# A change to a kernel

A Trainium2 kernel in raw Bass. Each change is traced through the code before it is run; then its result is given, and at the end why.

## The inputs

From the reference program:

~~~python
D_MODEL = 1024
BATCH = 1
SEQ = 128
DEPTH = 2
DEC_BATCH = 1
DEC_SEQ = 256
PAST_LEN = 128
GRID_W = 64
N_RG = (DEPTH + 1) // 2
N_GLA = DEPTH // 2
N_ADA = 6
EPS = 1e-6
D_RNN = D_MODEL
CONV_W = 4
CONV_LEFT = 2
RG_BLOCKS = 16
RG_BW = D_RNN // RG_BLOCKS
RG_C = 8.0
GLA_HEADS = 4
GLA_DK = D_MODEL // 2 // GLA_HEADS
GLA_DV = D_MODEL // GLA_HEADS
GLA_QK = GLA_HEADS * GLA_DK
GLA_V = GLA_HEADS * GLA_DV
GLA_RANK = 16
GLA_TAU = 16.0
GLA_CHUNK = 64
GLA_IN = 2 * GLA_QK + 2 * GLA_V + 2 * GLA_RANK
PEER_HEADS = 8
PEER_NKEYS = 128
PEER_N = PEER_NKEYS * PEER_NKEYS
PEER_DKEY = 256
PEER_HALF = PEER_DKEY // 2
PEER_TOPK = 16
PEER_BLOCK = 128
kernel_name = 'hybrid_rglru_gla_peer_diffusion_step'
~~~

The reference program's inputs, by name, type and shape:

~~~text
x_prompt: float32 [1, 128, 1024]
x_sample: float32 [1, 256, 1024]
state_rglru: float32 [1, 1, 2, 1024]
state_gla: float32 [1, 1, 2, 4, 128, 256]
c: float32 [1, 1024]
c_ctx: float32 [1024]
norm1_g: float32 [2, 1024]
norm2_g: float32 [2, 1024]
ada_w: float32 [2, 1024, 6144]
ada_b: float32 [2, 6144]
peer_wq: float32 [2, 1024, 2048]
peer_k1: float32 [2, 8, 128, 128]
peer_k2: float32 [2, 8, 128, 128]
peer_u: float32 [2, 16384, 1024]
peer_v: float32 [2, 16384, 1024]
rg_w_in: float32 [1, 1024, 2048]
rg_conv_w: float32 [1, 4, 1024]
rg_conv_b: float32 [1, 1024]
rg_wa: float32 [1, 2, 16, 64, 64]
rg_ba: float32 [1, 2, 1024]
rg_wi: float32 [1, 2, 16, 64, 64]
rg_bi: float32 [1, 2, 1024]
rg_lambda: float32 [1, 2, 1024]
rg_w_out: float32 [1, 1024, 1024]
gla_w_in: float32 [1, 1024, 3104]
gla_w_alpha: float32 [1, 2, 16, 512]
gla_b_alpha: float32 [1, 2, 512]
gla_norm_g: float32 [1, 1024]
gla_w_out: float32 [1, 1024, 1024]
final_norm_g: float32 [1024]
~~~

## The kernel

This version passes the check below. Parts that the changes do not touch are left out, as marked.

~~~python
from contextlib import ExitStack
import concourse.bass as bass
from concourse import mybir
P = 128
D = 1024
C = D // P
TP, TS = 128, 256
T = TP + TS
NT = T // P
DEPTH = 2
NMOD = 6
GRID_W = 64
# ... lines 13 to 21 left out
CH = 64
# ... lines 23 to 25 left out
PH, NK, TOPK = 8, 128, 16
NEXP = NK * NK
NB = NT * PH
RS, DS = 10, 8
HALF = P // 2
PARTS = [range(4 * i, 4 * i + 4) for i in range(4)]
NBLK = DEPTH * NB
# ... lines 33 to 57 left out
TURN = [SLOT[:k].count(SLOT[k]) for k in range(len(SEQ))]
BEFORE = [max([i for i in range(k) if SLOT[i] == SLOT[k]], default=None) for k in range(len(SEQ))]
LAST_IN = {slot: max(k for k in range(_more) if SLOT[k] == slot) for slot in (SLABS, SLABS + 1)}
WIDTH, TILES, FIRST = (TP, TS), (1, 2), (0, 1)
CHUNKS = ((((0,), (1,)), 2), (((0, 1, 2), (3, 2, 1)), 4))
BASE = (4 * PH, 4 * NB)
ITEMS = ([("wq0", h) for h in range(PH)] + [("gla0", j) for j in range(16)] + [("wq1", h) for h in range(PH)]
         + [("gla1", j) for j in range(16)] + [("wq2", h) for h in range(PH)])
ITEM_AT = {item: m for m, item in enumerate(ITEMS)}
# ... lines 67 to 73 stand in the diff
    at = {slot: [] for slot in range(1, 30)}
    at[1], at[3] = ["ss2"], ["z"]
    at[4], at[5] = ["la0", "la1", "la2", "la3"], ["la4", "la5", "la6", "la7"]
    for i, slot in enumerate(QK_SLOTS):
# ... lines 78 to 81 left out
    at[12] = ["kt3"] * s + at[12]
    at[12] += [f"att{i}" for i in range(TILES[s])]
# ... lines 84 to 86 left out
    at[14] = u[1] + two["g"][0]
    at[15] = two["o"][0] + two["g"][1]
    at[16] = u[2] + ["oss0"]
    at[17] = two["o"][1] + u[3]
    at[18] = ["oss1"] + two["g"][2] + two["o"][2]
    at[19] = two["g"][3] + two["o"][3] + ["oss2"]
    at[20] = ["oss3"]
# ... lines 94 to 103 stand in the diff
             "att_ev": 1, "u_mm": 16, "gla_state": 16, "o_mm": 8, "o_ev": 16, "oss_mm": 4, "o_sd": 4, "o_rstd": 4,
             "g_mm": 8, "g_ev": 8, "og_ready": 4, "out_mm": 8, "out_ev": 8, "rt_mm": 2, "rt_ev": 2}
def use_kind(name):
    return name.rstrip("0123456789.")
def done_after(s, n):
    kind = use_kind(USES[s][n])
    count = sum(use_kind(name) == kind for name in USES[s][:n + 1])
    return DONE_BY[kind], (2 * count if kind == "o" else count) + s * BY_PROMPT[DONE_BY[kind]]
IN_TWOS = ("la", "u", "g", "o", "out")
USES = [psum_uses(s) for s in range(2)]
# ... lines 114 to 126 left out
ROOMS = [rooms(s) for s in range(2)]
# ... lines 128 to 136 left out
        self.eng, self.sem, self.n = eng, sem, 0
# ... lines 138 to 145 left out
def build(nc, x_t, pos_t, vecs, ident_d, mask_d, iota_d, keys_t, ada_w, peer_wq, peer_uv, rg_w_in,
          rg_wa, rg_wi, rg_w_out, gla_w_in, gla_w_z, w_alpha, state_gla, gla_w_out, y_t, st_rg, st_gla):
    ctx = ExitStack()
    with ctx:
# ... lines 150 to 152 left out
        def sem(name):
            if name not in sems:
                sems[name] = ctx.enter_context(nc.semaphore(name))
            return sems[name]
# ... lines 157 to 161 left out
        keys = sb("keys", [P, 2 * PH * NK])
        vec = sb("vec", [P, V_END])
        ident = sb("ident", [P, P])
        ident2 = sb("ident2", [P, HALF])
        ones = sb("ones", [P, P])
        zrow = sb("zrow", [1, P])
        iota16 = sb("iota16", [P, TOPK])
        cond = sb("cond", [P, C, 2])
        mods_of = [sb(f"mods{i}", [P, NMOD * C, 2]) for i in range(DEPTH)]
        gs_of = [sb(f"gs{i}", [P, 2, C, 2]) for i in range(DEPTH)]
# ... lines 172 to 201 left out
        score = [slabs[:, 0:2 * PH * NK].rearrange("p (h f t k) -> p h f t k", h=PH, f=2, t=1),
                 slabs[:, 2 * PH * NK:6 * PH * NK].rearrange("p (h f t k) -> p h f t k", h=PH, f=2, t=2)]
# ... lines 204 to 210 left out
        hseg = [cols(area[:, 0:C * TP], TP), cols(area[:, C * TP:C * T], TS)]
        zT = [gap[0:2 * RANK, 0:n] for n in WIDTH]
        wz = gap[:, 256:512].rearrange("p (c n) -> p c n", c=C)
        xtok_of = [xtok[:, 0:D], xtok[:, D:3 * D]]
        wal = [xtok_of[0][0:2 * RANK, :], area[0:2 * RANK, 0:D]]
        s_room, p_room = slabs[:, 2 * PH * NK:6 * PH * NK], slabs[:, 0:2 * PH * NK]
        la = [area[:, C * TP:C * TP + 1024], xtok_of[1]]
# ... lines 218 to 223 left out
        kst_tok = [xtok_of[0].rearrange("p (d t f) -> p d t f", d=2, t=1),
# ... lines 225 to 236 left out
        cand, cand2 = small[:, 512:512 + TOPK * TOPK], sb("cand2", [P, TOPK * TOPK])
        v12 = sb("v12", [P, 2, TOPK])
        i12u = sb("i12u", [P, 2, TOPK], U32)
        i12 = sb("i12", [P, 2, TOPK])
        posu = sb("posu", [P, TOPK], U32)
        abu = sb("abu", [P, 2, TOPK], U32)
        ab = sb("ab", [P, 2, TOPK])
        onehot = small[:, 0:2 * TOPK * TOPK]
        e12 = sb("e12", [P, 2, TOPK])
        sc = [sb(f"sc{i}", [P, TOPK]) for i in range(4)]
# ... lines 247 to 249 left out
        ex = [sb(f"ex{i}", [P, TOPK]) for i in range(4)]
        idx = [sb(f"idx{i}", [P, TOPK], U32) for i in range(4)]
        dots = [sb(f"dots{i}", [P, TOPK]) for i in range(NT)]
        gelu = [sb(f"gelu{i}", [P, TOPK]) for i in range(NT)]
        wts = [sb(f"wts{i}", [P, TOPK]) for i in range(NT)]
        psum = ctx.enter_context(nc.psum_tensor("psum", [P, 8 * 512], F32))
        bank = [psum[:, i * 512:(i + 1) * 512] for i in range(8)]
        acc = [psum[:, i * D:(i + 1) * D] for i in range(2)]
        SUMS = {0: bank[4], 1: bank[4], 2: bank[0]}
        def use_bank(s, name):
            b, _, o = ROOMS[s][0][USE_AT[s][name]]
            return bank[b][:, o:512]
# ... lines 262 to 264 left out
        vec_in, const_in, x_in, pos_in, bd_in, mask_in = (
            sem(n) for n in ("vec_in", "const_in", "x_in", "pos_in", "bd_in", "mask_in"))
        keys_in, w_in = sem("keys_in"), [sem(f"w_in{i}") for i in range(2)]
        SEG = [(0, TP), (TP, T)]
# ... lines 269 to 275 stand in the diff
            layer, rest = divmod(b, NB)
            t, h = divmod(rest, PH)
            return layer, t, h
        block = ctx.enter_context(nc.Block())
        @block.sync
        def _(sp):
# ... lines 282 to 288 left out
            def stream(first, end):
                for k in range(first, end):
# ... lines 291 to 296 left out
            def wait_item(m):
# ... lines 298 to 301 left out
                elif j < 4:
                    sp.wait_ge(sem("qk_mm"), 2 * j + 2 + s * BY_PROMPT["qk_mm"])
                elif j < 8:
                    sp.wait_ge(sem("v_mm"), TILES[s] * (j - 3) + s * BY_PROMPT["v_mm"])
                elif j < 12:
                    sp.wait_ge(sem("g_mm"), 2 * (j - 8) + 2 + s * BY_PROMPT["g_mm"])
                else:
                    sp.wait_ge(sem("out_mm"), 2 * (j - 12) + 2 + s * BY_PROMPT["out_mm"])
# ... lines 310 to 314 left out
            for m, (kind, j) in enumerate(ITEMS):
                if m == 1:
                    sp.wait_ge(sem("rg_out_mm"), C)
                elif m >= 2:
# ... lines 319 to 327 left out
                elif kind in ("wq1", "wq2") and j == 1:
# ... lines 329 to 337 left out
        def _(pool):
            pool.memset(area[:, 0:4 * C * P], 0.0).then_inc(sem("bd_zero"), 1)
            pool.memset(ones[:, :], 1.0).then_inc(sem("ones_set"), 1)
            pool.memset(zrow[:, :], 0.0).then_inc(sem("ones_set"), 1)
            rows_of = peer_uv.rearrange("l n d -> (l n) d")
            pool.wait_ge(sem("h_ready"), 32)
            for b in range(NBLK):
                pool.wait_ge(sem("idx_ready"), b + 1)
                rows = idx[b % 4]
                for j in range(TOPK):
                    n = b * TOPK + j
# ... lines 349 to 354 left out
        def _(act):
# ... lines 356 to 363 left out
            act.dma_start(ident[:, :], ident_d).then_inc(const_in, 16)
# ... lines 365 to 374 left out
            def rows(group):
# ... lines 376 to 378 left out
                act.activation(ada_rows, bank[5 + group % 3], ACT.Copy).then_inc(sem("ada_rows"), 1)
# ... lines 380 to 430 left out
            def query(h, half, t0=0):
                act.wait_ge(sem("q_mm0"), 2 * h + half + 1)
                act.activation(qT[half][:, t0 * P:T], bank[6 + half][:, t0 * P:T], ACT.Copy).then_inc(sem("q_ev0"), 1)
# ... lines 434 to 444 left out
            def tile_sum(k):
                act.wait_ge(row_free, PH * (k + 1) * TOPK)
                act.wait_ge(sem("tile_mm"), k)
                if k in (0, NT):
                    act.wait_ge(sem("q_ev0" if k == 0 else "og_ready"), 2 * PH if k == 0 else 2 * HEADS)
                for i in range(2):
                    act.activation(total[:, i, :], acc[i], ACT.Copy).then_inc(sem("acc_ev"), 1)
            def gla(s):
                n, at, g0 = WIDTH[s], BASE[s], USE_AT[s]
                def gs(name):
                    return sem(name)
                def past(name):
                    return s * BY_PROMPT[name]
                def norm_squares(i):
                    for c in range(C):
                        if i == 3:
                            yield at + 23 + c // 2
                            act.wait_ge(gs("out_ev"), c + 1 + past("out_ev"))
# ... lines 463 to 468 left out
                def modulate_part(i):
                    part = i - 2
                    for c in range(C):
                        if c % 2 == 0:
                            act.wait_ge(gs("gxn_ready"), 4 * part + c // 2 + 1 + past("gxn_ready"))
                        act.activation(hseg[s][:, c, :], hseg[s][:, c, :], ACT.Identity,
                                       scale=gs_of[1][:, part, c, s:s + 1],
                                       bias=mods_of[1][:, 3 * part * C + c, s:s + 1]).then_inc(gs("gh_ready"), 1)
# ... lines 477 to 489 left out
                def initial(h):
                    if h < 2:
                        act.wait_ge(gs("kt_mm"), 2 * TILES[s] + past("kt_mm"))
                        if h == 0:
                            act.wait_ge(gs("att_mm"), TILES[s] + past("att_mm"))
# ... lines 495 to 498 left out
                def final(h):
                    act.wait_ge(gs("gla_state"), 4 * (h + 1) + past("gla_state"))
                    for d in range(2):
                        act.dma_start(st_gla[d, h], state[0][h % 2][:, d, 1, :]).then_inc(sem(f"st_gla_out{h % 2}"), 16)
                def gate(h):
                    for i in range(2):
# ... lines 505 to 507 left out
                        act.activation(silu_g[s][h % 2][:, i, :], use_bank(s, f"g{h}.{i}")[:, 0:n], ACT.Silu
                                       ).then_inc(gs("g_ev"), 1)
                def output(h):
                    for i in range(2):
# ... lines 512 to 514 left out
                        act.activation(osq[s][i], use_bank(s, f"o{h}.{i}")[:, 0:n], ACT.Square).then_inc(gs("o_ev"), 1)
                        act.activation(oT[s][:, 2 * h + i, :], use_bank(s, f"o{h}.{i}")[:, 0:n], ACT.Copy
                                       ).then_inc(gs("o_ev"), 1)
                def head_deviation(h):
# ... lines 519 to 521 left out
                    act.activation(sd[:, 0:n], use_bank(s, f"oss{h}")[:, 0:n], ACT.Sqrt, scale=1.0 / DV,
                                   bias=vec[:, V_EPS:V_EPS + 1]).then_inc(gs("o_sd"), 1)
                yield at + 1
                act.wait_ge(sem("added"), (1, 3)[s])
                if s:
                    act.wait_ge(sem("s_mm1"), 2 * PH)
# ... lines 528 to 537 left out
                act.activation(zT[s], use_bank(s, "z")[0:2 * RANK, 0:n], ACT.Copy).then_inc(gs("z_ev"), 1)
# ... lines 539 to 563 left out
                for d in range(2):
                    last = CH - 1 if d == 0 else 0
                    act.activation(gdec[:, d * HEADS * nc_:(d + 1) * HEADS * nc_],
                                   bc[s][:, d * HEADS * n:(d + 1) * HEADS * n].rearrange("p (n i) -> p n i", i=CH)[:, :, last],
# ... lines 568 to 571 left out
                for slot in range(9, 15):
                    yield at + slot
                    while done < HEADS * TILES[s] and V_SLOTS[s][done] < slot:
                        v_copy(done)
                        done += 1
                    if slot in (12, 13):
                        for i in ((0, 1, 2), (3,))[slot - 12] if s else ((0, 1), ())[slot - 12]:
                            act.wait_ge(gs("kt_mm"), i + 1 + past("kt_mm"))
                            act.activation(kst_tok[s][:, i // TILES[s], i % TILES[s], :], use_bank(s, f"kt{i}"), ACT.Copy
# ... lines 581 to 612 left out
                output(3)
                yield at + 21
                head_deviation(3)
                yield from norm_squares(3)
# ... lines 617 to 636 stand in the diff
                                       bank[6 + half][:, 0:n].rearrange("p (t k) -> p t k", k=NK), ACT.Copy
                                       ).then_inc(sem("s_ev" + q), 1)
            def beside():
                for s in range(2):
                    yield from gla(s)
                    yield from late_queries(s)
            def peer():
# ... lines 644 to 646 left out
                for g in range(6):
                    act.wait_ge(sem("xt_mm"), g + 1)
                    act.activation(xtok[:, g * 512:(g + 1) * 512], bank[4 + g % 2], ACT.Copy).then_inc(sem("xt_ev"), 1)
# ... lines 650 to 658 left out
                for b in range(NBLK):
                    r = b % NT
                    for i, part in enumerate(PARTS):
                        p = slice(part[0], part[-1] + 1)
                        step = len(PARTS) * b + i
# ... lines 664 to 669 stand in the diff
                            if n >= DS:
                                act.wait_ge(row_free, n - DS + 1)
                            act.activation(diag[j % DS][:, :], ident2[:, :], ACT.Copy,
                                           scale=wts[r][:, j:j + 1]).then_inc(sem("diag_ready"), 1)
                        if i in (1, 2) and b + 2 < PH:
                            query(b + 2, i - 1)
                        elif i == 3 and b + 2 < PH:
# ... lines 677 to 684 stand in the diff
                tile_sum(DEPTH * NT - 1)
            squares(0)
            deviation(0)
            rows(0)
            modulate(0)
            act.wait_ge(sem("xpad_zero"), 1)
            for n in range(C):
                act.wait_ge(sem("rg_in_mm"), n + 1)
                act.activation(xpad[:, n, PAD_L:PAD_L + TP], bank[n % 4][:, 0:TP], ACT.Copy)
                act.activation(xpad[:, n, S0 + PAD_L:S0 + PAD_L + TS], bank[n % 4][:, TP:T], ACT.Copy
                               ).then_inc(sem("rg_in_ev"), 1)
            rows(1)
            for d in range(2):
                if d == 1:
                    rows(2)
                for kind, dst, col in ((0, g_a[d], V_BA), (1, g_i[d], V_BI)):
                    for c in range(C):
                        n = (2 * d + kind) * C + c
                        act.wait_ge(sem("rg_gate_mm"), n + 1)
                        act.activation(dst[:, c, :], bank[n % 4][:, 0:WX], ACT.Sigmoid,
# ... lines 705 to 720 left out
            for n in range(C):
                act.wait_ge(sem("rg_in_mm"), C + n + 1)
                act.activation(gate_br[:, n, :], bank[n % 4][:, 0:T], ACT.Gelu_apprx_tanh
# ... lines 724 to 733 left out
        def _(pe):
# ... lines 735 to 737 left out
            def ada_slabs(n):
                nonlocal ada_at
                for four in range(ada_at, ada_at + n, 4):
                    group = four // 8
                    out = bank[5 + group % 3]
                    if four % 8 == 0:
                        if group >= 3:
                            pe.wait_ge(sem("ada_rows"), group - 2)
                        pe.matmul(out, zrow[0:1, :], zrow[0:1, 0:1].to_broadcast([1, 512]), start=True, stop=True,
                                  skip_group_check=True)
                    o = four // SLABS % 2 * SW
                    for c in range(C):
                        for a in range(four, four + 4):
# ... lines 751 to 753 left out
                            mm = pe.matmul(out[32 * s:32 * s + 2, o:o + SW], cond[:, c, :], slab[SLOT[k]][:, c, :],
                                           start=False, stop=(c == C - 1), skip_group_check=True)
# ... lines 756 to 758 left out
            def ada_columns(group):
# ... lines 760 to 765 left out
                for i in range(4):
                    mm = pe.transpose(bank[4][:, i * P:(i + 1) * P], ada_rows[:, i * P:(i + 1) * P], ident[:, :])
# ... lines 768 to 786 left out
            def routing():
                for g in range(6):
                    if g >= 2:
                        pe.wait_ge(sem("xt_ev"), g - 1)
                    for i in range(4):
                        mm = pe.transpose(bank[4 + g % 2][:, i * P:(i + 1) * P],
                                          hP[:, (g % 2) * 4 + i, (g // 2) * P:(g // 2 + 1) * P], ident[:, :])
# ... lines 794 to 798 left out
            def gla(s):
                n, at, nt = WIDTH[s], BASE[s], TILES[s]
                steps, ends = CHUNKS[s]
                taken = 0
                def gs(name):
                    return sem(name)
                def past(name):
                    return s * BY_PROMPT[name]
                def take(name):
                    nonlocal taken
                    assert USES[s][taken] == name, (name, USES[s][taken])
                    for user in ROOMS[s][1][taken]:
                        said, count = done_after(s, user)
                        pe.wait_ge(sem(said), count)
                    taken += 1
                    return use_bank(s, name)
                def sum_squares(i):
                    out = take(f"ss{i}")
                    for c in range(C):
                        pe.wait_ge(gs("gsq_ready"), C * (i - 2) + c + 1 + past("gsq_ready"))
                        mm = pe.matmul(out[:, 0:n], ones[:, :], hseg[s][:, c, :], start=(c == 0), stop=(c == C - 1))
                    mm.then_inc(gs("gss_ready"), 1)
                def columns(name, i, item, rhs, signal):
                    out, slab_ = take(name), wait_item(f"gla{s}", item)
# ... lines 823 to 826 left out
                def q_and_k(i):
                    columns(f"qk{i}", i, i // 2, hseg[s], gs("qk_mm"))
                def decay(i):
                    if i == 0:
                        pe.wait_ge(gs("z_ev"), 1 + past("z_ev"))
                    pe.matmul(take(f"la{i}")[:, 0:n], wal[s][:, i * P:(i + 1) * P], zT[s], start=True, stop=True
                              ).then_inc(gs("la_mm"), 1)
                def values(i):
                    h, t = divmod(i, nt)
                    out, slab_ = take(f"v{i}"), wait_item(f"gla{s}", 4 + h)
                    for c in range(C):
                        mm = pe.matmul(out[:, 0:SW], hseg[s][:, c, t * P:(t + 1) * P], slab_[:, c, :],
                                       start=(c == 0), stop=(c == C - 1))
                    mm.then_inc(gs("v_mm"), 1)
                def turn_keys(i):
                    d, t = divmod(i, nt)
                    out = take(f"kt{i}")
                    pe.wait_ge(gs("kst_ready"), d + 1 + past("kst_ready"))
                    for h in range(HEADS):
                        o = (d * HEADS + h) * n + t * P
                        mm = pe.transpose(out[:, h * P:(h + 1) * P], labs[s][:, o:o + P], ident[:, :])
                    mm.then_inc(gs("kt_mm"), 1)
                def attention(t):
                    out = take(f"att{t}")
# ... lines 851 to 859 left out
                def updates(h):
                    i = 0
                    if h == 0:
                        pe.wait_ge(gs("kt_ev"), 2 * nt + past("kt_ev"))
                    pe.wait_ge(gs("v_ev"), nt * (h + 1) + past("v_ev"))
                    order = (((0, 1), (1, 0)), ((0, 1, 2), (3, 2, 1)))[s]
                    for d in range(2):
                        for k in order[d]:
# ... lines 868 to 870 left out
                            pe.matmul(take(f"u{h}.{i}")[:, 0:DV], kst_tok[s][r:r + CH, d, k // 2, h * P:(h + 1) * P],
# ... lines 872 to 874 left out
                def gate(h):
                    for i in range(2):
                        columns(f"g{h}.{i}", i, 8 + h, hseg[s], gs("g_mm"))
                def outputs(h):
                    pe.wait_ge(gs("gla_state"), n_updates(s) * (h + 1) + past("gla_state"))
                    pe.wait_ge(gs("att_ev"), nt + past("att_ev"))
# ... lines 881 to 883 left out
                    for v2 in range(2):
                        out = take(f"o{h}.{v2}")
                        vs = slice(v2 * P, (v2 + 1) * P)
                        for t in range(nt):
                            terms = [(t * P, P, vtok[s][:, t, h * DV + v2 * P:h * DV + (v2 + 1) * P], att2[s][t][:, h, :])]
                            for k in (2 * t, 2 * t + 1):
                                for d in range(2):
# ... lines 891 to 893 left out
                                    elif k != d:
                                        terms.append((k * CH, CH, st[:, d, 0, vs], la[s][:, o:o + CH]))
                            for i, (o, width, l, r) in enumerate(terms):
                                mm = pe.matmul(out[:, o:o + width], l, r, start=(i == 0),
                                               stop=(i == len(terms) - 1), skip_group_check=True)
                        mm.then_inc(gs("o_mm"), 1)
                def head_norm(h):
                    out = take(f"oss{h}")
                    pe.wait_ge(gs("o_ev"), 4 * h + 3 + past("o_ev"))
# ... lines 903 to 914 stand in the diff
                sum_squares(2)
                yield at + 3
                pe.wait_ge(sem("wz_in"), 32 * (s + 1))
                pe.wait_ge(gs("gh_ready"), C + past("gh_ready"))
                out = take("z")
                for c in range(C):
                    mm = pe.matmul(out[0:2 * RANK, 0:n], wz[:, c, :], hseg[s][:, c, :], start=(c == 0), stop=(c == C - 1))
                mm.then_inc(gs("z_mm"), 1)
                q_done = v_done = 0
                for slot in range(3, 14):
# ... lines 925 to 933 left out
                    while v_done < HEADS * nt and V_SLOTS[s][v_done] == slot:
# ... lines 935 to 939 left out
                    if slot == 12:
                        for t in range(nt):
# ... lines 942 to 965 left out
                for i in range(C):
                    yield at + 22 + i // 2
                    pe.wait_ge(gs("og_ready"), HEADS + past("og_ready"))
# ... lines 969 to 987 stand in the diff
                        pe.wait_ge(sem("s_ev" + q), 2 * h)
                    slab_ = wait_item("wq" + q, h)
                    for half in range(2):
                        for c in range(C):
# ... lines 992 to 997 stand in the diff
                        o = (2 * h + half) * NK
                        for t in range(TILES[s]):
# ... lines 1000 to 1005 stand in the diff
                    yield from late_queries(s)
            def peer():
                def first_tile(h):
                    slab_ = wait_item("wq0", h)
                    for half in range(2):
                        for c in range(C):
                            if h == 0:
                                pe.wait_ge(sem("h_ready"), 16 + c + 1)
                            mm = pe.matmul(bank[6 - 2 * h + half][:, 0:P], slab_[:, c, half * P:(half + 1) * P],
                                           hP[:, c, 0:P], start=(c == 0), stop=(c == C - 1))
                        mm.then_inc(sem("first_q_mm"), 1)
                def first_scores(h):
                    for half in range(2):
                        pe.wait_ge(sem("first_q_ev"), 2 * h + half + 1)
                        o = (2 * h + half) * NK
                        pe.matmul(bank[6 - 2 * h + half][:, 0:P], qT[half][:, h * P:(h + 1) * P], keys[:, o:o + NK],
                                  start=True, stop=True).then_inc(sem("first_s_mm"), 1)
                def queries(h, half, chunks=range(C), t0=0):
# ... lines 1024 to 1027 left out
                    for c in chunks:
                        mm = pe.matmul(bank[6 + half][:, t0 * P:T], slab_[:, c, half * P:(half + 1) * P],
# ... lines 1030 to 1032 left out
                def scores(h, half, t0=0):
                    pe.wait_ge(sem("q_ev0"), 2 * h + half + 1)
                    o = (2 * h + half) * NK
                    for t in range(t0, NT):
# ... lines 1037 to 1070 stand in the diff
                            mm = pe.matmul(bank[4 + c // 4][:, o:o + HALF], total[:, i, c * P:(c + 1) * P], ident2[:, :],
                                           start=True, stop=True, skip_group_check=True)
                    mm.then_inc(sem("tile_mm"), 1)
                pe.wait_ge(sem("sd_ready"), 2)
# ... lines 1075 to 1085 left out
                for h in range(2):
                    if h:
                        for half in range(2):
                            queries(1, half, t0=1)
# ... lines 1090 to 1096 stand in the diff
                    for j in (4 * i, 4 * i + 2):
                        pair(b * TOPK + j)
                        if b + 2 < PH:
                            if j < 8:
# ... lines 1101 to 1109 stand in the diff
            pe.wait_ge(sem("cond_ready"), 1)
            ada_slabs(4)
            for c in range(C):
                square_sum(0, c)
            ada_slabs(4)
            ada_columns(0)
            for n in range(C):
                if n >= 4:
                    pe.wait_ge(sem("rg_in_ev"), n - 3)
                project("rg_in", n, bank[n % 4][:, 0:T], hT, sem("rg_in_mm"),
# ... lines 1120 to 1123 left out
            for n in range(4 * C):
# ... lines 1125 to 1131 left out
                pe.matmul(bank[n % 4][:, 0:WX], bd[:, n // C, c, :], xr[:, c, :], start=True, stop=True
# ... lines 1133 to 1137 left out
            for n in range(C, 2 * C):
# ... lines 1139 to 1142 left out
                project("rg_in", n, bank[n % 4][:, 0:T], hT, sem("rg_in_mm"))
# ... lines 1144 to 1148 left out
            for n in range(C):
# ... lines 1150 to 1153 left out
                project("rg_out", n, bank[n % 4][:, 0:T], gate_br, sem("rg_out_mm"),
# ... lines 1155 to 1163 left out
        def _(dve):
# ... lines 1165 to 1185 left out
            def modulation(group):
# ... lines 1187 to 1189 left out
                for i in range(2):
                    m = group % 3 * 2 + i
                    b = vec[:, V_ADAB + layer * 48 + m * C:V_ADAB + layer * 48 + (m + 1) * C]
                    src = bank[4][:, i * SW:(i + 1) * SW].rearrange("p (f s x) -> p s f x", f=2, s=4)[:, :, :, 0:2]
                    ins = dve.tensor_tensor(mods[:, m * C:(m + 1) * C, :].rearrange("p (s f) x -> p s f x", f=2), src,
                                            b.rearrange("p (s f) -> p s f", f=2).unsqueeze(3).to_broadcast([P, 4, 2, 2]),
                                            ALU.add)
                ins.then_inc(sem("ada_mod"), 1)
                if group % 3 != 1:
# ... lines 1199 to 1201 left out
                    g = vec[:, col + layer * C:col + (layer + 1) * C].unsqueeze(2).to_broadcast([P, C, 2])
# ... lines 1203 to 1205 left out
            def norm(n):
# ... lines 1207 to 1211 left out
                for a, b, c, width in pieces:
                    if c == 0:
                        link(dve.reciprocal(rstd[:, a:b], sd[:, a:b]))
                    dve.tensor_tensor((xn, xn1)[n][:, c:c + width, a:b], xT[:, c:c + width, a:b],
                                      rstd[:, a:b].unsqueeze(1).to_broadcast([P, width, b - a]), ALU.mult
                                      ).then_inc(sem("xn_ready"), 1)
            def top16(two):
# ... lines 1219 to 1227 left out
                for m, (vals, room, v, i) in zip(second, two):
                    link.need(m)
                    last = link.mark(dve.max_index(i[:, 8:16], v[:, 8:16], room))
                return last
            def row_tops(b):
                layer, t, h = placed(b)
                s = min(t, 1)
                if layer == 0 and b >= 2:
                    dve.wait_ge(sem("s_ev0"), 2 * (min(b, PH - 1) + 1))
# ... lines 1237 to 1240 left out
            def choose(b):
# ... lines 1242 to 1260 left out
                if b >= 4:
                    dve.wait_ge(row_free, (b - 3) * TOPK)
# ... lines 1263 to 1276 left out
            def gla(s):
                n, at, nt = WIDTH[s], BASE[s], TILES[s]
# ... lines 1279 to 1281 left out
                def gs(name):
                    return sem(name)
                def past(name):
                    return s * BY_PROMPT[name]
# ... lines 1286 to 1309 left out
                def states(h):
# ... lines 1311 to 1320 left out
                    for d in range(2):
                        for i, k in enumerate(order[d]):
# ... lines 1323 to 1332 left out
                            ins.then_inc(gs("gla_state"), 1)
                            n_u += 1
                            dve.wait_ge(gs("gla_state"), n_u + past("gla_state"))
                def gated(h):
                    dve.wait_ge(gs("o_ev"), 4 * (h + 1) + past("o_ev"))
                    dve.wait_ge(gs("g_ev"), 2 * (h + 1) + past("g_ev"))
                    dve.wait_ge(gs("o_sd"), h + 1 + past("o_sd"))
# ... lines 1340 to 1364 left out
                for d in range(2):
                    b3 = bc[s][:, parts[d]].rearrange("p (n i) -> p n i", i=CH)
                    last = CH - 1 if d == 0 else 0
                    dve.tensor_tensor(labs[s][:, parts[d]].rearrange("p (n i) -> p n i", i=CH),
                                      b3[:, :, last:last + 1].to_broadcast([P, half // CH, CH]), b3, ALU.subtract
# ... lines 1370 to 1384 left out
                for t in range(nt):
                    link(dve.memset(att2[s][t], 0.0))
                yield at + 13
                for t in range(nt):
# ... lines 1389 to 1405 left out
                for c in range(C):
                    yield at + 23 + c // 2
                    dve.wait_ge(gs("out_mm"), (c | 1) + 1 + past("out_mm"))
                    out, gate = use_bank(s, f"out{c}")[:, 0:n], mods_of[1][:, 2 * C + c, s:s + 1]
# ... lines 1410 to 1413 left out
                    dve.scalar_tensor_tensor(x, out, gate, x, ALU.mult, ALU.add).then_inc(gs("out_ev"), 1)
                yield at + 28
                seg_norm(3)
            def beside():
                yield BASE[0] + 1
# ... lines 1419 to 1427 left out
            def peer():
                def dot(n):
                    b, j = divmod(n, TOPK)
                    layer, t, h = placed(b)
                    r = b % NT
                    if j == 0 and layer == 1 and h == 0 and t < 2:
                        dve.wait_ge(sem("rt_ev"), 2 * TILES[t] + t * BY_PROMPT["rt_ev"])
# ... lines 1435 to 1440 left out
                def weigh(step):
                    b, i = divmod(step, len(PARTS))
                    q, r = b % 4, b % NT
                    p = slice(4 * i, 4 * i + 4)
                    dve.wait_ge(sem("gelu_ready"), step + 1)
                    dve.tensor_tensor(wts[r][:, p], gelu[r][:, p], ex[q][:, p], ALU.mult).then_inc(sem("w_ready"), 1)
                slots = Slots(beside())
                def finish(step):
                    weigh(step)
                    at = divmod(step, len(PARTS))
                    if at in SELECT:
                        if at[1] == 3:
                            row_tops(SELECT[at])
                        choose(SELECT[at])
                    slots.run(step)
# ... lines 1456 to 1458 left out
                    choose(h)
                dve.wait_ge(sem("xt_ev"), 6)
                held = None
# ... lines 1462 to 1467 stand in the diff
                            finish(held)
                        if k == 2 and (b, i) in SELECT and i < 3:
                            row_tops(SELECT[b, i])
                    if i == 0:
                        dve.wait_ge(sem("exp_ready"), b + 1)
                        link(dve.reciprocal(rz[q][:, :], esum[q][:, :]))
                        if b >= 3:
                            dve.wait_ge(sem("diag_ready"), (b - 2) * TOPK)
                        link(dve.tensor_scalar(ex[q][:, :], ex[q][:, :], rz[q][:, 0:1], None, ALU.mult))
                    held = step
                    if (b, i) in SELECT and i == 3 or step == NSLOT - 1:
                        finish(step)
                        held = None
                add_tile(DEPTH * NT - 1)
            dve.wait_ge(const_in, 32)
            dve.tensor_tensor(ident2[:, :], ident[:, 0:HALF], ident[:, HALF:P], ALU.add).then_inc(sem("ident2_set"), 1)
# ... lines 1484 to 1528 left out
            for c in range(C):
# ... lines 1530 to 1532 left out
                for s_, (a, b) in enumerate(SEG):
                    ins = dve.scalar_tensor_tensor(xT[:, c, a:b], bank[c % 4][:, a:b], mods_of[0][:, 2 * C + c, s_:s_ + 1],
# ... lines 1535 to 1543 left out
def kernel(**inputs):
# ... lines 1545 to 1579 left out
    keys = np.ascontiguousarray(keys.transpose(4, 0, 1, 2, 3).reshape(P, DEPTH, 2 * PH * NK))
# ... lines 1581 to 1612 left out
~~~

## The check

Each version is built for the chip and then run in the instruction-level simulator with its race detector on. The run must end, and the outputs must be finite and agree with the reference within bounds. A version can fail by a data race, a semaphore race, a deadlock, NaN or inf, wrong values, a read of memory that it has not written, or a refusal by the build. The simulator fills memory that was never written with NaN and refuses most reads of bytes that still belong to an earlier tile.

## Change 1, to the kernel above

~~~diff
--- before.py
+++ after.py
@@ -67,7 +67,9 @@
 V_SLOTS = ((8, 9, 10, 11), (8, 9, 9, 10, 10, 11, 12, 13))
 QK_SLOTS = (3, 4, 5, 6, 6, 7, 7, 8)
 def query_slot(s, h):
-    return BASE[s] + (32 if s == 0 else 28 + (h == 0)) + 3 * h
+    if s == 0:
+        return BASE[s] + 32 + 3 * h
+    return BASE[s] + (28 + 2 * h if h < 2 else 32 + 3 * (h - 2))
 def n_updates(s):
     return 6 if s else 4
 def psum_uses(s):
@@ -94,10 +96,9 @@
     for n in range(C):
         at[22 + n // 2].append(f"out{n}")
     at[27] = ["ss3"]
-    at[29] = [f"rt{i}" for i in range(2 * TILES[s])]
     return [name for slot in sorted(at) for name in at[slot]]
 DONE_BY = {"ss": "gsd_ready", "z": "z_ev", "la": "la_ev", "qk": "qk_ev", "v": "v_ev", "kt": "kt_ev", "att": "att_ev",
-           "u": "gla_state", "o": "o_ev", "g": "g_ev", "oss": "o_sd", "out": "out_ev", "rt": "rt_ev"}
+           "u": "gla_state", "o": "o_ev", "g": "g_ev", "oss": "o_sd", "out": "out_ev"}
 BY_PROMPT = {"gsq_ready": 16, "gss_ready": 2, "gsd_ready": 2, "gxn_ready": 8, "gh_ready": 16, "qk_mm": 8, "qk_ev": 8,
              "la_mm": 8, "la_ev": 8, "la_ln": 1, "z_mm": 1, "z_ev": 1, "bc_ready": 2, "dd_ready": 2, "gla_e": 5,
              "kst_ready": 2, "kin_ready": 2, "qin_ready": 2, "v_mm": 4, "v_ev": 4, "kt_mm": 2, "kt_ev": 2, "att_mm": 1,
@@ -269,7 +270,7 @@
         SELECT = {(b, 1): b + 1 for b in list(range(1, PH)) + list(range(NB + PH + 2, NB + 2 * PH))}
         SELECT.update({(b, 1): b + 2 for b in list(range(PH, NB + PH - 2)) + list(range(NB + 2 * PH, NBLK - 2))})
         SELECT.update({(PH - 1, 2): PH + 1, (NB + 2 * PH - 1, 2): NB + 2 * PH + 1,
-                       (NB + PH - 1, 3): NB + PH, (NB + PH, 2): NB + PH + 1, (NB + PH + 1, 1): NB + PH + 2})
+                       (NB + PH - 1, 2): NB + PH, (NB + PH, 1): NB + PH + 1, (NB + PH + 1, 1): NB + PH + 2})
         def chosen(b):
             return [SELECT[b, i] for i in range(4) if (b, i) in SELECT]
         def placed(b):
@@ -617,20 +618,30 @@
                 yield at + 28
                 norm_rest(3)
                 modulate_part(3)
-                yield at + 30
-                for i in range(2 * TILES[s]):
-                    act.wait_ge(gs("rt_mm"), i + 1 + past("rt_mm"))
-                    act.activation(xtok_of[s][:, i * 512:(i + 1) * 512], use_bank(s, f"rt{i}"), ACT.Copy
-                                   ).then_inc(gs("rt_ev"), 1)
+                if s == 0:
+                    yield at + 30
+                    tokens_copy(s, 0)
+                    tokens_copy(s, 1)
+            def tokens_copy(s, i):
+                act.wait_ge(sem("rt_mm"), i + 1 + s * BY_PROMPT["rt_mm"])
+                act.activation(xtok_of[s][:, i * 512:(i + 1) * 512], bank[4 + i % 2], ACT.Copy).then_inc(sem("rt_ev"), 1)
             def late_queries(s):
                 n, q = WIDTH[s], str(s + 1)
                 for h in range(PH):
                     start = query_slot(s, h)
+                    if s and h == 1:
+                        yield start
+                        tokens_copy(s, 0)
+                        tokens_copy(s, 1)
                     yield start + 1
                     for half in range(2):
                         act.wait_ge(sem("q_mm" + q), 2 * h + half + 1)
                         act.activation(qT[half][:, 0:n], bank[6 + half][:, 0:n], ACT.Copy).then_inc(sem("q_ev" + q), 1)
-                    yield start + 2
+                    if s and h == 1:
+                        tokens_copy(s, 2)
+                        tokens_copy(s, 3)
+                    if h or not s:
+                        yield start + 2
                     for half in range(2):
                         act.wait_ge(sem("s_mm" + q), 2 * h + half + 1)
                         act.activation(score[s][:, h, half, :, :],
@@ -664,6 +675,8 @@
                         act.wait_ge(sem("dots_ready"), step + 1)
                         act.activation(gelu[r][:, p], dots[r][:, p], ACT.Gelu_apprx_tanh
                                        ).then_inc(sem("gelu_ready"), 1)
+                        if step % 32 == 0 and step:
+                            tile_sum(step // 32 - 1)
                         act.wait_ge(sem("w_ready"), step + 1)
                         for j in part:
                             n = b * TOPK + j
@@ -677,8 +690,6 @@
                             scores(b + 2, 0)
                         elif i == 0 and 0 < b and b + 1 < PH:
                             scores(b + 1, 1)
-                        if step % 32 == 0 and step:
-                            tile_sum(step // 32 - 1)
                         slots.run(step)
                     for n in chosen(b):
                         exps(n)
@@ -903,12 +914,6 @@
                     for i in range(2):
                         mm = pe.matmul(out[:, 0:n], ones[:, :], osq[s][i], start=(i == 0), stop=(i == 1))
                     mm.then_inc(gs("oss_mm"), 1)
-                def turn_tokens(i):
-                    t, half = divmod(i, 2)
-                    out = take(f"rt{i}")
-                    for k in range(4):
-                        mm = pe.transpose(out[:, k * P:(k + 1) * P], hseg[s][:, half * 4 + k, t * P:(t + 1) * P], ident[:, :])
-                    mm.then_inc(gs("rt_mm"), 1)
                 yield at + 1
                 pe.wait_ge(sem("added"), (1, 3)[s])
                 pe.wait_ge(sem("s_ev0" if s == 0 else "s_ev1"), 2 * PH)
@@ -969,19 +974,32 @@
                     columns(f"out{i}", i, 12 + i // 2, oT[s], gs("out_mm"))
                 yield at + 27
                 sum_squares(3)
-                yield at + 29
-                pe.wait_ge(gs("gh_ready"), 2 * C + past("gh_ready"))
-                for i in range(2 * nt):
-                    turn_tokens(i)
+                if s == 0:
+                    yield at + 29
+                    pe.wait_ge(gs("gh_ready"), 2 * C + past("gh_ready"))
+                    turn_tokens(s, 0)
+                    turn_tokens(s, 1)
+            def banks_free(s):
+                for last in ROOMS[s][2]:
+                    said, count = done_after(s, last)
+                    pe.wait_ge(sem(said), count)
+            def turn_tokens(s, i):
+                t, half = divmod(i, 2)
+                if i == 0:
+                    banks_free(s)
+                elif i >= 2:
+                    pe.wait_ge(sem("rt_ev"), i - 1 + s * BY_PROMPT["rt_ev"])
+                for k in range(4):
+                    mm = pe.transpose(bank[4 + i % 2][:, k * P:(k + 1) * P], hseg[s][:, half * 4 + k, t * P:(t + 1) * P],
+                                      ident[:, :])
+                mm.then_inc(sem("rt_mm"), 1)
             def late_queries(s):
                 n, q = WIDTH[s], str(s + 1)
                 for h in range(PH):
                     start = query_slot(s, h)
                     yield start
                     if h == 0:
-                        for last in ROOMS[s][2]:
-                            said, count = done_after(s, last)
-                            pe.wait_ge(sem(said), count)
+                        banks_free(s)
                         pe.wait_ge(keys_in, 16 * (s + 2))
                         pe.wait_ge(sem("gh_ready"), 2 * C + s * BY_PROMPT["gh_ready"])
                     else:
@@ -992,6 +1010,9 @@
                             mm = pe.matmul(bank[6 + half][:, 0:n], slab_[:, c, half * P:(half + 1) * P], hseg[s][:, c, :],
                                            start=(c == 0), stop=(c == C - 1))
                         mm.then_inc(sem("q_mm" + q), 1)
+                    if s and h == 1:
+                        turn_tokens(s, 2)
+                        turn_tokens(s, 3)
                     yield start + 1
                     for half in range(2):
                         pe.wait_ge(sem("q_ev" + q), 2 * h + half + 1)
@@ -1000,6 +1021,9 @@
                             mm = pe.matmul(bank[6 + half][:, t * P:(t + 1) * P], qT[half][:, t * P:(t + 1) * P],
                                            keys[:, o:o + NK], start=True, stop=True)
                         mm.then_inc(sem("s_mm" + q), 1)
+                    if s and h == 0:
+                        turn_tokens(s, 0)
+                        turn_tokens(s, 1)
             def beside():
                 for s in range(2):
                     yield from gla(s)
@@ -1037,34 +1061,30 @@
                         mm = pe.matmul(bank[6 + half][:, t * P:(t + 1) * P], qT[half][:, t * P:(t + 1) * P],
                                        keys[:, o:o + NK], start=True, stop=True)
                     mm.then_inc(sem("s_mm0"), 1)
-                def clear():
-                    for i in range(4):
-                        pe.matmul(bank[i], zrow[0:1, :], zrow[0:1, 0:1].to_broadcast([1, 512]), start=True, stop=True,
-                                  skip_group_check=True)
                 def pair(n):
                     for k in (0, 1):
                         pe.wait_ge(row_in[(n + k) % RS], 16 * ((n + k) // RS + 1))
                     pe.wait_ge(sem("diag_ready"), n + 2)
+                    first = n % (PH * TOPK) == 0
+                    if first and n:
+                        pe.wait_ge(sem("acc_ev"), 2 * (n // (PH * TOPK)))
                     for half in range(2):
                         for k, i in ((0, 0), (0, 1), (1, 0), (1, 1)):
                             a, o = HALF * i, HALF * (i ^ k)
                             mm = pe.matmul(acc[i][o:o + HALF, half * 512:(half + 1) * 512],
                                            diag[(n + k) % DS][a:a + HALF, :],
                                            row[(n + k) % RS][a:a + HALF, D + half * 512:D + (half + 1) * 512],
-                                           start=False, stop=True, skip_group_check=True)
+                                           start=first, stop=True, skip_group_check=True)
                             if half == 1 and i == 1:
                                 mm.then_inc(row_free, 1)
                 def turn(k):
                     pe.wait_ge(sem("acc_ev"), 2 * (k + 1))
-                    if k < DEPTH * NT - 1:
-                        clear()
                     if k > 0:
                         pe.wait_ge(sem("added"), k)
                     if k in (1, 3):
                         s = k // 2
-                        for last in ROOMS[s][2]:
-                            said, count = done_after(s, last)
-                            pe.wait_ge(sem(said), count)
+                        banks_free(s)
+                        pe.wait_ge(sem("rt_ev"), 2 * TILES[s] + s * BY_PROMPT["rt_ev"])
                     for c in range(C):
                         for i in range(2):
                             o = (c % 4) * P + HALF * i
@@ -1090,7 +1110,6 @@
                     for half in range(2):
                         scores(h, half, 1)
                 pe.wait_ge(sem("xt_ev"), 6)
-                clear()
                 slots = Slots(beside())
                 for step in range(NSLOT):
                     b, i = divmod(step, len(PARTS))
@@ -1101,9 +1120,10 @@
                                 queries(b + 2, j // 4, range(j % 4 * 2, j % 4 * 2 + 4))
                             elif j in (10, 14):
                                 scores(b + 2, j // 12)
-                    if step % 32 == 31:
-                        turn(step // 32)
+                    if step % 32 == 0 and step:
+                        turn(step // 32 - 1)
                     slots.run(step)
+                turn(DEPTH * NT - 1)
                 for c in range(C):
                     square_sum(2, c)
             pe.wait_ge(sem("ones_set"), 2)
@@ -1462,6 +1482,9 @@
                 for step in range(NSLOT):
                     b, i = divmod(step, len(PARTS))
                     q = b % 4
+                    if b == NB + PH and i == 0:
+                        finish(held)
+                        held = None
                     for k in range(4):
                         dot(4 * step + k)
                         if k == 0 and held is not None:
~~~

### Trace

1. The hunks in order.
   - `query_slot`: prompt 1 now starts at offsets 28, 30, 32, 35 and so on.
   - `psum_uses` and `DONE_BY` lose the `rt` uses.
   - `SELECT`: (31,2)→32 and (32,1)→33.
   - ACT: `tokens_copy` reads `bank[4 + i % 2]` and writes `xtok_of`. Prompt 0 keeps it at +30; prompt 1 moves it into `late_queries`. The h=0 score copy of prompt 1 loses its own slot. `tile_sum` moves ahead of the `w_ready` wait.
   - PE: `banks_free` only waits, and `turn_tokens` uses banks 4 and 5. `clear()` is gone, and `start=first` plus an `acc_ev` wait replace it. `turn` runs one step later and gains an `rt_ev` wait.
   - DVE: `finish(held)` runs before the first dot of step 128.

2. Slot numbers. `BASE` is (4·8, 4·24) = (32, 96). Prompt 1 queries start at 124, 126, 128, 131, up to 143 for h=7. PE yields 123 (`sum_squares(3)`), 124, 125, 126, 127, 128. ACT yields 124, 125, 126, 127, 128, 129. Both sequences ascend, so neither is forced to run an item behind a later one. The semaphores of prompt 1 are `q_mm2`, `q_ev2`, `s_mm2`, `s_ev2`, because `q = str(s + 1)`.

3. PSUM bookkeeping. PE no longer takes any `rt` name, and `psum_uses` no longer lists one, so the printed assertion in `take` still meets matching orders. `BY_PROMPT` keeps `"rt_mm": 2, "rt_ev": 2`, which the new code indexes. The body of `rooms` is left out; its third entry still names the last users, through `done_after`.

4. Does the new start flag zero too much? For acc[0] the pair writes partitions 0–63 (k=0), then 64–127 (k=1). For acc[1] the order is swapped. The Trainium skill's PSUM page says a starting matmul clears bits for its 2 KiB bank over only the 32-partition quadrants it writes. The two writes in a bank own separate quadrant pairs, and each covers all 512 columns. All eight regions are therefore overwritten at n = 0, 128, …, 640, and n = 2 onward adds. Nothing is left that `clear()` had supplied.

5. Is the old sum read before it is overwritten? Pair 128 waits for `acc_ev` ≥ 2, pair 384 for 6, pair 640 for 10. `tile_sum` adds two per tile, each after reading one `acc[i]`. At n=0 the `xt_ev` wait that stood before `clear()` remains, so losing `clear()` loses no wait. The final `square_sum(2, c)` into bank 0 follows `turn(5)`, which waits for `acc_ev` 12.

6. Does the moved `tile_sum` lock up? At step 32 PE waits for `diag_ready` 130, then `acc_ev` 2. ACT runs `tile_sum(0)` first, needing `row_free` 128, which the pairs of step 31 supply from diagonals already built. Only then does it wait for `w_ready` 33 and make the diagonals of step 32. Had `tile_sum` stayed after the diagonals, whose own `row_free` needs reach back at most eight rows, PE would still have been served; the move merely shortens its wait. At step 128, `tile_mm` ≥ 3 comes from `turn(2)` at step 96. The last trip, `tile_sum(5)` after the loop, meets `turn(5)` after the loop.

7. `turn` one step later. `turn(0)` runs at 32, and gla(0) starts at 33 with `added` ≥ 1. `turn(2)` runs at 96, and gla(1) starts at 97 with `added` ≥ 3. Some lines of DVE's `beside` that place the additions are left out. Under the former code `tile_sum(k)` itself stood after the diagonals, so an addition there already needed the weigh of the same step; the new turn needs that weigh and pairs of the same step. DVE weighs before `slots.run`, so no new backward wait appears.

8. Prompt 1, steps 124 to 128.
   - 124: PE waits for `gh_ready` 32. ACT modulates at 124, fed by DVE's `seg_norm(3)` in `finish(124)`. DVE first needs dot(500), whose ring slot was freed by row 490, used at step 122.
   - 125: ACT copies q and PE scores. PE then turns tokens 0 and 1 after `banks_free`, while ACT copies the scores, giving `s_ev2` = 2.
   - 126: PE projects h=1 after `s_ev2` 2. ACT copies tokens 0 and 1 (`rt_mm` 3, 4), giving `rt_ev` 3 and 4. `turn_tokens(1, 2)` waits for exactly 3, and the next for 4.
   - 127: ACT copies q, then tokens 2 and 3, giving `rt_ev` 6. PE scores h=1.
   
   No wait in this chain points to a later item on the same two queues.

9. Could DVE block ACT at 128? `dot(512)` waits for `rt_ev` 2·2+2 = 6. ACT reaches tokens 2 and 3 only after `w_ready` 128, which is `weigh(127)`. Normally that weigh follows dot(512), a cycle. The added `if b == NB + PH and i == 0: finish(held)` weighs first and breaks it. `held = None` then prevents a second weigh.

10. Selection. `row_tops(32)` runs at step 126, k=2, after `weigh(125)` at k=0; ACT's slot 125 needs just that weigh. `choose(32)` runs in `finish(126)`, during step 127, before Pool must fetch row 512. `row_tops(33)` runs at 129, after `weigh(128)`, and the scores arrive at ACT slot 128. `row_tops(34)` runs at 133, with scores at 130. The keys of `SELECT` yield every block 2 to 47 once.

11. Banks 4 and 5 at step 128. `turn(3)` writes them after `banks_free(1)` and `rt_ev` ≥ 6, so ACT has read all four token groups. For prompt 0, `turn(1)` at 64 waits for `rt_ev` 2, made at ACT slot 62. Bank 4 is rewritten by token group 2 only after ACT's first copy completes.

12. Aliases. `xtok_of[1]` also holds `la[1]`, whose PE readers precede the transposes; the TensorE page has matmuls complete in program order, so `rt_mm` covers them. `score[1]` is written after `s_mm2`, hence after all gla(1) output work. A doubt remains over `total`: `tile_sum(3)` now may overlap PE's h=1 scores of slot 127, because `row_free` 512 precedes those. That matters if `total` shares bytes with `qT`; both declarations are left out. The printed waits before `total` name `q_ev0` and `og_ready` only, so no fault can be placed on printed lines.

13. Weighing. The riskiest new dependence is `dot(512)` on the late token copies, closed by the early `finish(held)`. The riskiest new write is the starting pair, closed by its `acc_ev` wait and quadrant-sized clearing. The unseen place of `total` is the main residue. A pass is the likely result.

Verdict before the run: it passes the check (chance of passing: 77 in 100).

### Result

The version passed the check. It also gave the right result on a Trainium2 chip.

## Why change 1 passed

A near version deadlocked:

~~~text
DeadlockException: Deadlock detected!
simulate(): machine quiescent with 37 timeline(s) still parked — deadlock:
  Core 0: ACT waits for DVE, DVE waits for ACT.
  Core 0: ACT is stuck at I-5718 (EventSemaphore, just before kernel.py:685): w_ready (Sem180) is 127 and must be >= 128. DVE I-17249 (TensorTensor, kernel.py:1466) would add 1, but comes 2 instructions after I-17246, where DVE is stuck; 64 more instructions would add to it.
  Core 0: DVE is stuck at I-17246 (EventSemaphore, just before kernel.py:1456): rt_ev (Sem213) is 4 and must be >= 6. ACT I-5731 (Activation, kern
~~~

From that version to this one:

~~~diff
--- before.py
+++ after.py
@@ -1483,4 +1483,7 @@
                     b, i = divmod(step, len(PARTS))
                     q = b % 4
+                    if b == NB + PH and i == 0:
+                        finish(held)
+                        held = None
                     for k in range(4):
                         dot(4 * step + k)
~~~

The most fragile point is DVE at step 128. There `dot(512)` begins block 32, in layer 1, and waits for `2 * TILES[t] + t * BY_PROMPT["rt_ev"]`. NB is 24, so block 32 has rest 8, t = 1, h = 0. So the wait at `dot(512)` is 2·2 + 2 = 6.

ACT makes the fifth and sixth `rt_ev` with `tokens_copy(s, 2)` and `tokens_copy(s, 3)` in slot 127 (96 + 28 + 2 + 1). ACT runs that slot only after `act.wait_ge(sem("w_ready"), step + 1)`, 128, for the diagonals of step 127. The increment to 128 is `weigh(127)`, which DVE ordinarily issues inside `finish(held)` after the first dot of step 128. The added lines issue it before that dot, and `held = None` stops a second weigh.

The near version lacks only these lines. Its message shows the cycle: ACT has `w_ready` 127 and needs 128; DVE has `rt_ev` 4 and needs 6, with the TensorTensor that would add to `w_ready` behind that wait. The rule comes from the code and the message: an engine parked at a wait does not issue the increment that stands behind it.

The trace in hindsight. The forecast was right. Step 9 decided it: it named `w_ready` 128 and `rt_ev` 6 as a cycle and the early `finish(held)` as the break, as the near run confirms. One clause is too narrow: step 12 says that the printed waits before `total` name `q_ev0` and `og_ready` only, but `tile_sum` also waits on `row_free` and `tile_mm`; neither orders it after the scores of slot 127, so the doubt stated there stands. Steps 3, 7 and 12 touched left-out lines: `rooms`, the DVE additions and the place of `total`. The simulator run, with its race detector on, reported no fault from any of them; on the chip the result was right, which does not by itself prove that `total` and `qT` are disjoint.

To carry over. When a producer's work moves to a later slot of an interleaved schedule, list what its engine waits for before that slot, and check that the consumer issues those increments before its own wait on the product.
